# A change to a kernel

A Trainium2 kernel in Tile. Each change is traced through the code before it is run; then its result is given, and at the end why.

## The inputs

From the reference program:

~~~python
D_MODEL = 1024
BATCH = 1
SEQ = 256
DEPTH = 1
MEM_LEN = 256
HEAD_DIM = 64
MIX_WIDTH = D_MODEL
DA_WIDTH = MIX_WIDTH // 2
SB_WIDTH = MIX_WIDTH - DA_WIDTH
DA_HEADS = DA_WIDTH // (2 * HEAD_DIM)
DA_V = 2 * HEAD_DIM
SB_HEADS = SB_WIDTH // HEAD_DIM
DA_Q_COLS = DA_HEADS * 2 * HEAD_DIM
DA_K_COLS = DA_HEADS * 2 * HEAD_DIM
DA_V_COLS = DA_HEADS * DA_V
SB_COLS = SB_HEADS * HEAD_DIM
IN_COLS = DA_Q_COLS + DA_K_COLS + DA_V_COLS + 3 * SB_COLS
ROT_DIM = HEAD_DIM // 4
ROPE_THETA = 500000.0
X_HEADS = 4
X_HEAD_DIM = D_MODEL // X_HEADS
D_FF = 4 * D_MODEL
Q_BLOCK = 128
EPS = 1e-6
ROPE_THETA_2 = 10000.0
NORM_EPS = 1e-6
NEG = -1e30
NSA_HEADS = 12
NSA_KV_GROUPS = 3
NSA_HPG = NSA_HEADS // NSA_KV_GROUPS
CMP_BLOCK = 32
CMP_STRIDE = 16
CMP_HIDDEN = 256
SLC_BLOCK = 64
SLC_TOPK = 16
WIN_SIZE = 512
SLC_Q_BLOCK = 64
WIN_Q_BLOCK = 128
DIL_PAIRS = ((128, 1), (512, 4), (2048, 16))
DIL_GROUPS = len(DIL_PAIRS)
DIL_HPG = 4
DIL_HEADS = DIL_GROUPS * DIL_HPG
def setup_inputs(seed=0):
    out = dict(first_inputs(seed))
    for name, value in second_inputs(seed + 1).items():
        if name != "x":
            out[name + "_2"] = value
    return out
def setup_inputs(seed=0):
    import zlib
    import numpy as np
    out = dict(_drawn_inputs(seed))
    spreads = {}
    factors = {'lambda_k1': 3.127,
     'lambda_q2': 3.306,
     'g_subln': 4.834,
     'g_cross': 8.0,
     'g_mem': 8.0,
     'g_mlp': 3.211,
     'norm1_g_2': 7.557,
     'q_norm_a_2': 8.0,
     'k_norm_cmp_2': 8.0,
     'k_norm_slc_2': 8.0,
     'k_norm_win_2': 8.0,
     'cmp_k_pos_2': 5.913,
     'q_norm_b_2': 8.0,
     'k_norm_b_2': 8.0,
     'norm2_g_2': 8.825,
     'cmp_v_pos_2': 6.064}
    for name, (base, spread) in spreads.items():
        noise = np.random.default_rng([zlib.crc32(name.encode()), seed]).standard_normal(out[name].shape)
        drawn = base * np.exp(spread * noise) if base else spread * noise
        out[name] = __import__('jax').numpy.asarray(drawn.astype(out[name].dtype))
    for name, factor in factors.items():
        out[name] = (out[name] * factor).astype(out[name].dtype)
    return out
~~~

## The kernel

This version passes the check below. Parts that the changes do not touch are left out, as marked.

~~~python
import math
from contextlib import ExitStack
import numpy as np
import concourse.bass as bass
import concourse.tile as tile
from concourse import mybir
F32 = mybir.dt.float32
F32R = mybir.dt.float32r
I32 = mybir.dt.int32
AF = mybir.ActivationFunctionType
ALU = mybir.AluOpType
AX = mybir.AxisListType
PSUM = bass.MemoryType.PSUM
P = 128
T = 256
NT = 2
D = 1024
KC = 8
HD = 64
FF = 4096
EPS = 1e-6
BIG = 1e30
NCMP = 15
DA_H = 4
SB_H = 8
X_H = 4
NSA_H = 12
NSA_G = 3
DIL = ((128, 1), (512, 4), (2048, 16))
LAM_INIT = 0.8 - 0.6 * math.exp(-0.3 * 0)
MAIN_SET = "natural_log_exp_and_others"
GAINS = ("g_mix", "g_cross", "g_mem", "g_mlp", "g_final", "norm1_g_2", "norm2_g_2")
HEAD_GAINS = ("q_norm_a_2", "k_norm_slc_2", "k_norm_win_2", "q_norm_b_2", "k_norm_b_2", "k_norm_cmp_2")
WEIGHTS = ("w_in", "w_out", "w_xq", "w_xkv", "w_xo", "w_up", "w_down", "w_in_2", "cmp_k_w1_2", "cmp_k_w2_2",
           "cmp_v_w1_2", "cmp_v_w2_2", "w_o_a_2", "w_o_b_2", "w_out_2", "w_up_2", "w_down_2")
def shape_constants():
# ... lines 37 to 59 left out
    def cs(pos):
        ang = (pos.astype(np.float32)[:, None] * inv2[None, :]).astype(np.float32).astype(np.float64)
        return np.stack([np.cos(ang), np.sin(ang)], 1).astype(np.float32)
    c["rope2"] = np.ascontiguousarray(cs(np.arange(T)).reshape(NT, P, 2, half).transpose(1, 0, 2, 3))
    cc = np.minimum(cend, T - 1)
    c["ropec"] = np.tile(cs(cc), (NSA_G, 1, 1))
# ... lines 66 to 69 left out
def two_pi_pieces():
    rest, out = 2 * math.pi, []
    for _ in range(4):
        e = math.floor(math.log2(rest)) - 6
        p = math.floor(rest / 2.0 ** e) * 2.0 ** e
        out.append(p)
        rest -= p
    out.append(rest)
    return out
FILL_KEYS, FILL_SCORES, FILL_VALUES, FILL_DIL_SCORES, FILL_DIL_VALUES = 4, 1.5, 1, 2, 1
TRANSPOSE_DELAY = 2
LAST_PIECES = ((0, 1), (2, 3), (4, 5), (6,), (7,))
class Filler:
    def __init__(self, *gens):
        self.gens, self.debt = list(gens), 0.0
    def fill(self, work):
        self.debt += work
        while self.debt > 0 and self.gens:
            try:
                self.debt -= next(self.gens[0])
            except StopIteration:
                self.gens.pop(0)
        if not self.gens:
            self.debt = 0.0
    def flush(self):
        self.fill(1e9)
def run(gen):
    for _ in gen:
        pass
PAIR = (slice(0, 64), slice(64, 128))
class Builder:
    def __init__(self, ctx, tc, I, O):
        self.tc, self.nc, self.I, self.O = tc, tc.nc, I, O
        tp = lambda name, bufs, **kw: ctx.enter_context(tc.tile_pool(name=name, bufs=bufs, **kw))
        self.cp = tp("const", 1)
        self.sp = tp("main", 1)
        self.wp = tp("weights", 1)
        self.ps = tp("psum", 1, space=PSUM)
        self.n = 0
        self.dma = None
        self.z_read = []
        self.pt_made = None
    CLASSES = ((32, "c0", 28), (256, "c1", 7), (512, "c2", 7), (816, "c3", 7), (2048, "c8", 8))
    def both(self, i, earlier):
        for e in earlier:
            self.after(i, e, mybir.DependencyClass.Sync)
    def after(self, later, earlier, how=mybir.DependencyClass.NoSync):
        self.tc.add_manual_dep(later.ins, earlier.ins.name, mybir.DependencyInfo(
            how, mybir.DependencyReason.DATA), reason="table order")
    def with_tables(self, name, before, calls):
        nc = self.nc
        pre = nc.scalar.preload_act_table_set(name)
        self.after(pre, before)
        for call in calls:
            i = call()
            self.after(i, pre)
            pre = i
        self.after(nc.scalar.preload_act_table_set(MAIN_SET), pre)
    def t(self, shape, tag, bufs=None, dt=F32, pool=None):
        self.n += 1
        name = f"{tag}_{self.n}"
        if bufs is None:
            n = int(np.prod(shape[1:]))
            _, tag, bufs = next(c for c in self.CLASSES if c[0] >= n)
        return (pool or self.sp).tile(list(shape), dt, name=name, tag=tag, bufs=bufs)
    def G(self, shape=(P, 512)):
        return self.t(shape, "G", 3, pool=self.ps)
    def Z(self, shape=(P, 512)):
        return self.t(shape, "Z", 2, pool=self.ps)
    def X(self, shape=(P, 512)):
        return self.t(shape, "X", 2, pool=self.ps)
    def Oo(self, shape=(P, 512)):
        return self.t(shape, "O", 1, pool=self.ps)
    def const(self, name, shape, dt=F32, src=None, temp=None, eng=None):
        t = self.t(shape, temp, self.NP if temp == "p" else None) if temp else self.cp.tile(
            shape, dt, name="c_" + name)
        i = (eng or self.nc.sync).dma_start(t, self.I[name] if src is None else src)
        if self.dma is not None:
            self.after(i, self.dma)
        return t
    NRAW, NPART, NP = 6, 8, 10
    STEP = 16
    def wunit(self, src, j, n, dmas=1, before=None, hold_lo=None):
        nc = self.nc
        half = -(-j // 2) if n <= 268 or j == 2 else 2
        if j == 6:
            half = 4
        raws = []
        nh = -(-j // half)
        dmas = max(1, dmas // nh)
        for h in range(nh):
            k0, k1 = h * half, min(j, (h + 1) * half)
            raws.append(self.t([P, k1 - k0, n], "wraw", self.NRAW, pool=self.wp))
            for i in range(dmas):
                j0, j1 = k0 + i * (k1 - k0) // dmas, k0 + (i + 1) * (k1 - k0) // dmas
                if before:
                    before(h * dmas + i)
                self.dma = nc.sync.dma_start(raws[h][:, j0 - k0:j1 - k0], src[:, j0:j1])
        parts = {}
        rows, cols = (2, n) if n <= 268 else (1, n // max(1, n // 512))
        for j0 in range(0, j, rows):
            for c0 in range(0, n, cols):
                hi, lo = [self.t([P, 512 + self.STEP], tag, self.NPART, F32R, self.wp)[:, :rows * cols].rearrange(
                    "p (r c) -> p r c", r=rows) for tag in ("whi", "wlo")]
                h = j0 // half
                r = raws[h][:, j0 - h * half:j0 - h * half + rows, c0:c0 + cols]
                nc.scalar.activation(hi, r, AF.Copy)
                i = nc.vector.tensor_tensor(out=lo, in0=r, in1=hi, op=ALU.subtract)
                if hold_lo is not None:
                    self.after(i, hold_lo)
                parts[j0 // rows, c0 // cols] = hi, lo
        def get(k, c0=0, c1=n):
            b = c0 // cols
            return tuple(a[:, k % rows, c0 - b * cols:c1 - b * cols] for a in parts[k // rows, b])
        return get
    def wcols_ahead(self, w, c0):
        nc, n = self.nc, 256
        src = w[:, c0:c0 + n].rearrange("(k p) n -> p k n", p=P)
        raw = []
        for i in range(2):
            raw.append(self.t([P, 4, n], "wraw", self.NRAW, pool=self.wp))
            nc.sync.dma_start(raw[i], src[:, 4 * i:4 * i + 4])
        hi = self.t([P, KC, n], "wbh", dt=F32R)
        lo = self.t([P, KC, n], "wbl", dt=F32R)
        for j in range(0, KC, 2):
            self.split1(hi[:, j:j + 2], lo[:, j:j + 2], raw[j // 4][:, j % 4:j % 4 + 2])
        return lambda k, c0=0, c1=n: (hi[:, k, c0:c1], lo[:, k, c0:c1])
    def wcols(self, w, c0, n=256, dmas=1, before=None):
        return self.wunit(w[:, c0:c0 + n].rearrange("(k p) n -> p k n", p=P), KC, n, dmas, before)
    def wrows(self, w, r0, nr=2, hold_lo=None):
        return self.wunit(w[r0 * P:(r0 + nr) * P, :].rearrange("(k p) n -> p k n", p=P), nr, D, hold_lo=hold_lo)
    def mm3(self, out, w, x, first, last):
        mm = self.nc.tensor.matmul
        mm(out, w[0], x[0], start=first, stop=False, skip_group_check=True)
        mm(out, w[1], x[0], start=False, stop=False, skip_group_check=True)
        mm(out, w[0], x[1], start=False, stop=last, skip_group_check=True)
    def act(self, chunk, gain=None, nk=KC):
        nc = self.nc
        hi = self.t([P, nk, T], "acth", dt=F32R)
        lo = self.t([P, nk, T], "actl", dt=F32R)
        self.split(hi, lo, chunk, gain, range(nk))
        return hi, lo
    def split(self, hi, lo, chunk, gain, ks):
        for k in ks:
            self.split1(hi[:, k], lo[:, k], chunk(k), None if gain is None else gain[:, k:k + 1])
    def split1(self, hi, lo, c, g=None, scale=None):
        nc = self.nc
        if g is None and scale is None:
            nc.scalar.activation(hi, c, AF.Copy)
            return nc.vector.tensor_tensor(out=lo, in0=c, in1=hi, op=ALU.subtract)
        else:
            s = g if g is not None else scale
            nc.scalar.activation(hi, c, AF.Copy, scale=s)
            nc.vector.scalar_tensor_tensor(out=lo, in0=c, scalar=s, in1=hi, op0=ALU.mult, op1=ALU.subtract)
    def gemm_t(self, units, x, outs=None, nm=2, where=None, nk=KC):
        if outs is None:
            outs = []
        outs += [(where or self.G)((P, 2, T)) for _ in units]
        for k in range(nk):
            for u, o in zip(units, outs[-len(units):]):
                for m in range(nm):
                    self.mm3(o[:, m], u(k, m * P, m * P + P), (x[0][:, k], x[1][:, k]),
                             first=(k == 0 and m == 0), last=(k == nk - 1))
                yield 0.327 * nm
    def gemm_n(self, u, x, n, outs, where=None):
# ... lines 235 to 241 left out
        for k in range(KC):
# ... lines 243 to 249 left out
            yield 0.00256 * n
    def acc_new(self, other=False):
        banks = (self.G, self.G, self.G, self.Oo) if other else (self.Z, self.X, self.Z, self.X)
        return [b((P, 2, T)) for b in banks]
    def acc_add(self, acc, w, j, x, first, last, ms=range(KC), late=False):
        if late:
            mm = self.nc.tensor.matmul
            for m in ms:
                wj = w(j, m * P, m * P + P)
                mm(acc[m // 2][:, m % 2], wj[0], x[0], start=(first and m % 2 == 0), stop=False, skip_group_check=True)
                mm(acc[m // 2][:, m % 2], wj[1], x[0], start=False, stop=False, skip_group_check=True)
            for m in ms:
                wj = w(j, m * P, m * P + P)
                mm(acc[m // 2][:, m % 2], wj[0], x[1], start=False, stop=False, skip_group_check=True)
            return
        for m in ms:
            self.mm3(acc[m // 2][:, m % 2], w(j, m * P, m * P + P), x, first=(first and m % 2 == 0), last=last)
    def sumsq(self, x, gain2=None, square=None, whole=False):
        nc = self.nc
        acc = self.t([P, T], "ss")
# ... lines 270 to 288 left out
        return accs if gain2 is None else (accs, [acc2[:, 0], acc2[:, 1]])
    def rsqrt(self, out, in_, scale):
        nc = self.nc
        v = self.t(list(out.shape), "rsv")
        y = self.t(list(out.shape), "rsy")
        nc.vector.tensor_scalar(out=v, in0=in_, scalar1=scale, scalar2=EPS, op0=ALU.mult, op1=ALU.add)
        nc.scalar.activation(y, v, AF.Ln)
        nc.scalar.activation(y, y, AF.Exp, scale=-0.5)
        nc.vector.scalar_tensor_tensor(out=v, in0=v, scalar=-0.5, in1=y, op0=ALU.mult, op1=ALU.mult)
        nc.vector.tensor_tensor(out=v, in0=v, in1=y, op=ALU.mult)
        nc.vector.scalar_tensor_tensor(out=out, in0=v, scalar=1.5, in1=y, op0=ALU.add, op1=ALU.mult)
# ... lines 300 to 318 left out
    def row(self, r, tag, after=None):
        ps = self.Oo()
        d = self.t([P, NT, P], "diag")
        for tt in range(NT):
            self.nc.vector.tensor_scalar(out=d[:, tt], in0=self.ident, scalar1=r[:, tt:tt + 1], scalar2=None,
                                         op0=ALU.mult)
        i = self.nc.tensor.matmul(ps[:, :T], self.ones, d.rearrange("p t q -> p (t q)"), start=True, stop=True)
        if after is not None:
            self.after(i, after)
        out = self.t([P, T], tag)
        self.row_copy = self.nc.scalar.activation(out, ps[:, :T], AF.Copy)
        return out
    def rstd_t(self, acc, n, tag):
        ps = self.Oo()
        self.nc.tensor.matmul(ps[:, :T], self.ones, acc, start=True, stop=True)
        r = self.t([P, T], tag)
        self.rsqrt(r, ps[:, :T], 1.0 / n)
        return r
    def transpose(self, out, in_):
        n = in_.shape[0]
        self.mark = self.nc.tensor.transpose(out, in_, self.ident[:n, :n])
    def setup(self):
        nc, I = self.nc, self.I
        nc.scalar.preload_act_table_set(MAIN_SET)
        self.ones = self.cp.tile([P, P], F32, name="ones")
# ... lines 344 to 354 left out
        self.gsub = self.cp.tile([P, 1], F32, name="gsub")
        nc.vector.tensor_scalar(out=self.gsub, in0=gains[:, 56:57], scalar1=1.0 - LAM_INIT, scalar2=None,
                                op0=ALU.mult)
        self.one = self.cp.tile([P, 1], F32, name="one")
        nc.vector.memset(self.one, 1.0)
        self.zero = self.cp.tile([P, 1, 1], F32, name="zero")
        nc.vector.memset(self.zero, 0.0)
        self.nones = self.cp.tile([P, P], F32, name="nones")
        nc.gpsimd.memset(self.nones, -1.0)
    def setup2(self):
        self.tri = self.const("tri", [P, P])
        self.masks = self.const("masks", [P, 4, 256])
        self.lam()
    def rope1(self):
# ... lines 369 to 371 left out
        posf = self.cp.tile([P, NT], F32, name="posf")
        nc.vector.tensor_copy(posf, pos)
        ang = self.cp.tile([P, NT, 8], F32, name="ang")
        n = self.cp.tile([P, NT, 8], F32, name="angn")
# ... lines 376 to 384 left out
        self.sin1 = self.cp.tile([P, NT, 8], F32, name="sin1")
        self.cos1 = self.cp.tile([P, NT, 8], F32, name="cos1")
# ... lines 387 to 393 left out
    def lam(self):
        nc = self.nc
        v = self.const("lambdas", [P, 4, HD], src=self.I["lambdas"].to_broadcast([P, 4, HD]), temp="lv")
        p = self.t([P, 2, HD], "lamp")
        s = self.cp.tile([P, 2], F32, name="lams")
        self.lamb = self.cp.tile([P, 1], F32, name="lamb")
        nc.vector.tensor_tensor(out=p, in0=v[:, 0:4:2], in1=v[:, 1:4:2], op=ALU.mult)
        nc.vector.tensor_reduce(out=s, in_=p, axis=AX.X, op=ALU.add)
        nc.scalar.activation(s, s, AF.Exp)
        nc.vector.tensor_tensor(out=self.lamb, in0=s[:, 0:1], in1=s[:, 1:2], op=ALU.subtract)
        nc.vector.tensor_scalar(out=self.lamb, in0=self.lamb, scalar1=LAM_INIT, scalar2=None, op0=ALU.add)
# ... lines 405 to 410 left out
        rb = r[:, None, :].to_broadcast([P, 2, T])
# ... lines 412 to 461 left out
    def strict(self, x):
        return self.nc.gpsimd.affine_select(out=x, in_=x, pattern=[[1, P]], compare_op=ALU.is_gt, fill=0.0, base=0,
                                     channel_multiplier=-1)
# ... lines 465 to 492 left out
    def da_transposed(self, qk):
        qT, kT = [], []
        for h in range(DA_H):
            if h % 2 == 0:
                q2, k2 = self.t([P, 2, T], "qT"), self.t([P, 2, T], "kT")
            qT.append(q2[:, h % 2])
            kT.append(k2[:, h % 2])
            self.q_pair_t(qT[h], [qk[:, tt, 2 * h:2 * h + 2] for tt in range(NT)])
            self.k_pair_t(kT[h], [qk[:, tt, 8 + 2 * h:10 + 2 * h] for tt in range(NT)])
        return qT, kT
    def q_pair_t(self, out, ins, where=None):
        ps = (where or self.X)()
        for tt, x in enumerate(ins):
            self.transpose(ps[:, tt * P:(tt + 1) * P], x.rearrange("p a d -> p (a d)"))
        self.nc.scalar.activation(out, ps[:, :T], AF.Copy, scale=-0.125)
    def k_pair_t(self, out, ins, where=None):
        ps = (where or self.X)()
        for tt, x in enumerate(ins):
            self.transpose(ps[:, (1 - tt) * P:(2 - tt) * P], x.rearrange("p a d -> p (a d)"))
        self.nc.scalar.activation(out, ps[:, :T], AF.Copy)
    def scores2(self, q, k):
        mm = self.nc.tensor.matmul
        zs = [self.Z(), self.Z()]
        for rs, z in zip(PAIR, zs):
            i = mm(z[:, 0:256], q[rs, P:T], k[rs, 0:256], start=True, stop=True)
            self.both(i, self.z_read)
        for rs, z in zip(PAIR, zs):
            mm(z[:, 256:384], q[rs, 0:P], k[rs, 128:256], start=True, stop=True)
        return zs
    def pv2(self, po, v0, v1, pts, first, last, made=None):
        mm = self.nc.tensor.matmul
        for a, rs in enumerate(PAIR):
            i = mm(po[rs, P:T], v1[a], pts[a][:, 256:384], start=first, stop=False, skip_group_check=True)
            self.both(i, [made or self.pt_made])
        for a, rs in enumerate(PAIR):
            mm(po[rs], v0[a], pts[a][:, 0:256], start=False, stop=last, skip_group_check=True)
    QS = (slice(0, 256), slice(256, 384))
    def masked_min(self, s, z1, z0, mask, m):
        for i, (z, mk) in enumerate(((z1, mask), (z0, mask[:, 0:P]))):
            r = self.nc.vector.tensor_tensor_reduce(out=s[:, self.QS[i]], in0=z, in1=mk, scale=1.0, scalar=3e38,
                                                    op0=ALU.add, op1=ALU.min, accum_out=m[:, i:i + 1])
        self.z_read = [r]
    def exps(self, s, m, sums):
        for i, sl in enumerate(self.QS):
            self.nc.scalar.activation(s[:, sl], s[:, sl], AF.Exp, scale=-1.0, bias=m[:, i:i + 1],
                                      accum_out=sums[:, i:i + 1])
    def scale_rows(self, p, f):
        a, b = self.QS
        self.nc.vector.tensor_scalar(out=p[:, a], in0=p[:, a], scalar1=f[:, 0:1], scalar2=None, op0=ALU.mult)
        self.nc.scalar.activation(p[:, b], p[:, b], AF.Copy, scale=f[:, 1:2])
    def probs_t(self, p):
        ps = self.X()
        self.transpose(ps[:, 0:P], p[:, 256:384])
        self.transpose(ps[:, P:T], p[:, P:T])
        self.transpose(ps[:, T:T + P], p[:, 0:P])
        pt = self.t([P, 384], "pt", 4)
        self.pt_made = self.nc.scalar.activation(pt, ps[:, :384], AF.Copy)
        return pt
    def pv(self, po, v0, v1, pt, first, last):
        mm = self.nc.tensor.matmul
        mm(po[:, P:T], v1, pt[:, 256:384], start=first, stop=False, skip_group_check=True)
        mm(po, v0, pt[:, 0:256], start=False, stop=last, skip_group_check=True)
# ... lines 555 to 576 left out
        po = self.Oo((P, T))
# ... lines 578 to 599 left out
    def rr(self, ss, tag):
        got = []
        def get():
            if not got:
                r = self.rstd_n([ss], D, tag + "n")
                got.extend((self.row(r, tag), r))
            return got
        return get
    def mem_act(self):
# ... lines 609 to 624 left out
        return (hi, lo), [ss]
    def out_rows(self, wsrc, order, x, first, acc=None, evac=None, hold_lo=None, fin=((0, 1), (2, 3), (4, 5), (6, 7))):
        acc = acc or self.acc_new()
        for i, u in enumerate(order):
# ... lines 629 to 640 left out
    def block1(self):
        nc, I = self.nc, self.I
# ... lines 643 to 647 left out
        yc = lambda k: (y[0][:, k], y[1][:, k])
# ... lines 649 to 651 left out
        F = Filler(self.sb_project(act, 1, rr, sb[1]))
# ... lines 653 to 656 left out
        F = Filler(self.da_project(act, rr()[1], da))
# ... lines 658 to 662 left out
        F = Filler(self.mem_project(mact, self.rr(mss, "mrb"), mk, mv))
# ... lines 664 to 678 left out
        def evac(sl, o):
            nc.vector.tensor_tensor(out=h1[:, sl], in0=o, in1=x[:, sl], op=ALU.add)
# ... lines 681 to 683 left out
        nc, I = self.nc, self.I
# ... lines 685 to 692 left out
        def q_out(u):
            nc.vector.scalar_tensor_tensor(out=q[:, 2 * u:2 * u + 2], in0=outs[u], scalar=-1.0 / 16,
                                           in1=rr()[0][:, None, :].to_broadcast([P, 2, T]), op0=ALU.mult, op1=ALU.mult)
# ... lines 696 to 712 left out
        def evac(sl, a):
            nc.vector.tensor_tensor(out=h2[:, sl], in0=a, in1=h[:, sl], op=ALU.add)
# ... lines 715 to 741 left out
        po = self.Oo((P, 2, T))
# ... lines 743 to 752 left out
        def relu2(u, o):
            s = self.t([P, 2, T], "ma")
            t = self.t([P, 2, T], "mt")
            nc.scalar.activation(t, o, AF.Relu)
            nc.vector.scalar_tensor_tensor(out=s, in0=o, scalar=0.0, in1=t, op0=ALU.max, op1=ALU.mult)
            if u % 2 == 0:
                a["tile"] = self.t([P, 2, 2, 2, T], "mhl", dt=F32R)
            hi, lo = a["tile"][:, u % 2, 0], a["tile"][:, u % 2, 1]
            self.split1(hi, lo, s)
            for j in range(2):
                a[2 * u + j] = hi[:, j], lo[:, j]
# ... lines 764 to 768 left out
        acc = None
# ... lines 770 to 781 left out
    def mlp_residual(self, h, out):
        nc = self.nc
        def finish(sl, acc, r2):
            n = sl.stop - sl.start
            t = self.t([P, n, T], "mt", 2)
            nc.vector.tensor_tensor(out=t, in0=acc, in1=r2[:, None, :].to_broadcast([P, n, T]), op=ALU.mult)
            nc.vector.tensor_tensor(out=out[:, sl], in0=t, in1=h[:, sl], op=ALU.add)
        return finish
    def before_block2(self, u):
        if u == 4:
            self.setup_block2()
        w = self.I["w_in_2"]
        if u == 11:
            self.ahead = [self.wcols_ahead(w, 768)]
        if u == 13:
            self.ahead.append(self.wcols_ahead(w, 0))
    def setup_block2(self):
# ... lines 799 to 803 left out
        self.headsel = self.const("headsel", [64, 4])
# ... lines 805 to 809 left out
        for i in range(5):
            r = cp.tile([P, NT, 2, HD], F32, name=f"rt{i}")
# ... lines 812 to 814 left out
        self.rtc = cp.tile([48, 2, HD], F32, name="rtc")
        self.rope_table(self.rtc, hg[0:48, 5], self.ropec)
        self.gg = cp.tile([P, 8], F32, name="gg")
        nc.vector.tensor_tensor(out=self.gg, in0=self.g["g_final"], in1=self.g["norm1_g_2"], op=ALU.mult)
    def rope_table(self, out, g, cs):
        nc, n = self.nc, out.shape[0]
        two = lambda ap: ap.rearrange("p (a b) -> p a b", a=2)
        nc.vector.tensor_tensor(out=two(out[:, 0]), in0=two(g), in1=cs[:, 0, None, :].to_broadcast([n, 2, 32]),
                                op=ALU.mult)
        nc.vector.scalar_tensor_tensor(out=out[:, 1, 0:32], in0=g[:, 32:64], scalar=-1.0, in1=cs[:, 1], op0=ALU.mult,
                                       op1=ALU.mult)
        nc.vector.tensor_tensor(out=out[:, 1, 32:64], in0=g[:, 0:32], in1=cs[:, 1], op=ALU.mult)
# ... lines 827 to 835 left out
        v2 = (lambda ap: ap) if len(dims) == 3 else (lambda ap: ap.rearrange("p (a h) -> p a h", a=dims[1]))
# ... lines 837 to 855 left out
    def blocks(self, kc2, v0, pos):
        nc = self.nc
        bk = self.t([P, 16, 3, 16], "bk")
        nc.gpsimd.memset(bk[:, :, :, NCMP:], 0.0)
        for g in range(3):
            src = kc2[:, v0 + g]
            lo = src[:, 0:240].rearrange("p (c j two) -> p j c two", j=8, two=2)[:, :, :, 0]
            hi = src[:, 16:256].rearrange("p (c j two) -> p j c two", j=8, two=2)[:, :, :, 0]
            for j0, x in ((0, lo), (8, hi)):
                nc.vector.tensor_tensor(out=bk[:, j0:j0 + 8, g, 0:NCMP], in0=x,
                                        in1=pos[:, j0:j0 + 8, None].to_broadcast([P, 8, NCMP]), op=ALU.add)
        return bk.rearrange("p j g c -> p j (g c)")
    def compress(self, b2, w1, res):
        nc = self.nc
        o = self.G()
        for half in range(2):
            w = self.t([P, 8, 256], "cw")
            nc.sync.dma_start(w, w1[half * 1024:(half + 1) * 1024, :].rearrange("(k p) n -> p k n", p=P))
            for k in range(8):
                kk = 8 * half + k
                rs = slice(64 * (k % 2), 64 * (k % 2) + 48)
                nc.tensor.matmul(o[rs, 0:256], b2[:, kk], w[:, k], start=(kk < 2), stop=(kk > 13),
                                 skip_group_check=True)
                yield 0.43
        t = self.t([48, 256], "cmpt")
        x = self.t([48, 256], "cmpx")
        nc.scalar.activation(t, o[64:112, 0:256], AF.Copy)
        nc.vector.tensor_tensor(out=x, in0=o[0:48, 0:256], in1=t, op=ALU.add)
        nc.scalar.activation(t, x, AF.Square)
# ... lines 885 to 892 left out
        g = self.t([P, 2, 48], "cmpg")
        nc.scalar.activation(e, ps[:, 0:96], AF.Exp, scale=-2.0 * math.sqrt(2.0 / math.pi))
        nc.vector.tensor_scalar(out=e, in0=e, scalar1=1.0, scalar2=None, op0=ALU.add)
        nc.vector.reciprocal(out=e, in_=e)
        nc.vector.tensor_tensor(out=g.rearrange("p m c -> p (m c)"), in0=ps[:, 96:192], in1=e, op=ALU.mult)
        res.append(g)
    def nsa_project(self, act, rr, res, q0):
        nc, w = self.nc, self.I["w_in_2"]
        kc2 = self.t([P, 6, T], "kc2")
        o = []
        yield from self.gemm_t([self.ahead[0]], act, o, where=self.Z)
        yield from self.gemm_t([self.wcols(w, 1024, 128)], act, o, 1, self.Z)
        rb, rrn = rr()
        outs = [o[0][:, 0], o[0][:, 1], o[1][:, 0]]
        for i, o in enumerate(outs):
            t = self.t([P, T], "kcs")
            nc.vector.tensor_tensor(out=t, in0=o, in1=rb, op=ALU.mult)
            for a in range(2):
                rs = slice(64 * a, 64 * a + 64)
                nc.scalar.activation(kc2[0:64, 2 * i + a], t[rs], AF.Copy)
                nc.scalar.activation(kc2[64:128, 2 * i + a, 0:255], t[rs, 1:256], AF.Copy)
        nc.gpsimd.memset(kc2[64:128, :, 255:256], 0.0)
        yield from self.nsa_queries(act, rrn, 0, q0, self.ahead[1])
        bs = [self.blocks(kc2, 0, self.pos_k), self.blocks(kc2, 3, self.pos_v)]
        kv = self.t([P, NT, 804], "kv")
        res += [bs, kv]
        for u, n in enumerate((256, 256, 292)):
            o = []
            yield from self.gemm_n(self.wcols(w, 1152 + 256 * u, n), act, n, o, self.X if u == 2 else None)
            for tt in range(NT):
                nc.scalar.activation(kv[:, tt, 256 * u:256 * u + n], o[tt], AF.Copy, scale=rrn[:, tt:tt + 1])
    def nsa_keys(self, kv):
        nc = self.nc
        gate = self.t([P, 3, NSA_H, 2], "gate")
        e = self.t([P, NT, 36], "gatee")
        nc.scalar.activation(e, kv[:, :, 768:804], AF.Exp, scale=-1.0)
        nc.vector.tensor_scalar(out=e, in0=e, scalar1=1.0, scalar2=None, op0=ALU.add)
        for tt in range(NT):
            nc.vector.reciprocal(out=gate[:, :, :, 1 - tt], in_=e[:, tt].rearrange("p (h b) -> p b h", b=3))
        kn = [self.t([P, 6, 2, HD], "kn") for _ in range(NT)]
        xs = [kv[:, tt, 0:768].rearrange("p (a b) -> p a b", b=384)[:, :, 0:192].rearrange("p a (h d) -> p a h d", d=HD)
              for tt in range(NT)]
        self.norm_rope_k(xs, kn)
        kts = self.t([P, 3, 256], "kts")
        ktw = self.t([P, 3, 256], "ktw")
        def transposed():
            for g in range(3):
                for dst, h in ((kts, g), (ktw, 3 + g)):
                    self.k_pair_t(dst[:, g, 0:256], [kn[tt][:, h] for tt in range(NT)])
            return kts, ktw, gate
        return transposed
    def cmp_keys(self, hk, hv):
        nc, mm = self.nc, self.nc.tensor.matmul
        o = self.Oo()
        for m in range(2):
            mm(o[0:48, 0:HD], hk[:, m], self.w2k[:, m], start=(m == 0), stop=(m == 1))
        kc = self.t([48, 1, HD], "kcn")
        nc.scalar.activation(kc[:, 0], o[0:48, 0:HD], AF.Copy)
        kcn = self.t([48, 1, 2, HD], "kcd")
        self.norm_rope([kc], lambda tt, i: self.rtc[:, i], [kcn[:, :, 0]], 1)
        nc.vector.tensor_copy(kcn[:, :, 1], kcn[:, :, 0])
        ps = self.X()
        self.transpose(ps[:, 0:48], kcn.rearrange("p a b d -> p (a b d)"))
        kct = self.t([P, NSA_G, 2, 16], "kct")
        nc.gpsimd.memset(kct, 0.0)
        for a in range(2):
            rs = slice(64 * a, 64 * a + 64)
            nc.scalar.activation(kct[rs, :, a], ps[rs, 0:48].rearrange("p (g c) -> p g c", c=16), AF.Copy)
        rep = self.t([P, 2, 3, 4, 16], "hvrep")
        for m in range(2):
            nc.vector.tensor_copy(rep[:, m], hv[:, m].rearrange("p (g c) -> p g c", c=16)[:, :, None, :].to_broadcast(
                [P, 3, 4, 16]))
        o = self.Oo()
        for g in range(3):
            for m in range(2):
                mm(o[0:64, g * HD:(g + 1) * HD], rep[:, m, g].rearrange("p r c -> p (r c)"), self.w2v[:, m],
                   start=(m == 0), stop=(m == 1))
        vx = self.t([P, 3, 4, HD], "vx")
        nc.gpsimd.memset(vx[64:128], 0.0)
        ov = o[0:64, 0:192].rearrange("p (g d) -> p g d", d=HD)
        for h in range(4):
            nc.scalar.activation(vx[0:64, :, h], ov, AF.Copy, scale=self.headsel[:, h:h + 1])
        return kct, vx
    def norm_rope_k(self, xs, kn):
        nc = self.nc
        sq = self.t([P, NT, 6 * HD], "nsq")
        ss = self.t([P, NT, 6], "nss")
        rs = self.t([P, NT, 6], "nrs")
        for tt, x in enumerate(xs):
            nc.scalar.activation(sq[:, tt].rearrange("p (a h d) -> p a h d", a=2, d=HD), x, AF.Square)
        nc.vector.tensor_reduce(out=ss, in_=sq.rearrange("p t (h d) -> p t h d", d=HD), axis=AX.X, op=ALU.add)
        self.rsqrt(rs, ss, 1.0 / HD)
        for tt, x in enumerate(xs):
            xn = sq[:, tt].rearrange("p (a h d) -> p a h d", a=2, d=HD)
            nc.vector.tensor_tensor(out=xn, in0=x, in1=rs[:, tt].rearrange("p (a h) -> p a h", a=2)[
                :, :, :, None].to_broadcast([P, 2, 3, HD]), op=ALU.mult)
            b = self.t([P, 6, HD], "nrb", 2)
            for j in range(2):
                tab = self.rt[1 + j][:, tt]
                hs = slice(3 * j, 3 * j + 3)
                for i in range(2):
                    o, f = slice(32 * i, 32 * i + 32), slice(32 - 32 * i, 64 - 32 * i)
                    nc.gpsimd.tensor_tensor(out=b[:, hs, o], in0=xn[:, j, :, f],
                                            in1=tab[:, 1, None, o].to_broadcast([P, 3, 32]), op=ALU.mult)
                nc.vector.tensor_tensor(out=xn[:, j], in0=xn[:, j], in1=tab[:, 0, None, :].to_broadcast([P, 3, HD]),
                                        op=ALU.mult)
            x6 = sq[:, tt].rearrange("p (h d) -> p h d", d=HD)
            for i in range(2):
                nc.vector.tensor_tensor(out=kn[tt][:, :, i], in0=x6, in1=b, op=ALU.add)
    def nsa_queries(self, act, rrn, g, res, w=None):
        nc = self.nc
        q = self.t([P, NT, 4, HD], "qn")
        o = []
        yield from self.gemm_n(w or self.wcols(self.I["w_in_2"], 256 * g), act, 256, o)
        for tt in range(NT):
            nc.scalar.activation(q[:, tt], o[tt], AF.Copy, scale=rrn[:, tt:tt + 1])
        qs = [q[:, tt] for tt in range(NT)]
        self.norm_rope(qs, lambda tt, i: self.rt[0][:, tt, i], qs, 4)
        qt = self.t([P, 2, T], "qt")
        res += [qt, q]
    def nsa_queries_t(self, qt, q):
        for c in range(2):
            self.q_pair_t(qt[:, c], [q[:, tt, 2 * c:2 * c + 2] for tt in range(NT)])
    def nsa_cmp(self, g, qt, kct, gate):
        nc, R = self.nc, 4
        cz = self.t([P, R, 2, 16], "cz")
        z = self.Z((P, 2, 2, 2, 16))
        for c in range(2):
            for i in range(2):
                nc.tensor.matmul(z[:, c, i], qt[:, c, (1 - i) * P:(2 - i) * P], kct[:, g], start=(c == 0 and i == 0),
                                 stop=True, skip_group_check=True)
        for c in range(2):
# ... lines 1025 to 1031 left out
        nc.vector.tensor_tensor(out=cz3, in0=cz3, in1=mb, op=ALU.subtract)
        nc.scalar.activation(cz, cz, AF.Exp, scale=-1.0)
        sc = self.t([P, R, 2], "mx")
        nc.vector.tensor_reduce(out=sc, in_=cz, axis=AX.X, op=ALU.add)
# ... lines 1036 to 1043 left out
    def nsa_cmp_t(self, pc):
        pct = self.t([P, T], "pct")
        self.nc.gpsimd.memset(pct[64:128], 0.0)
        ps = self.X()
        for i in range(2):
            self.transpose(ps[0:64, (1 - i) * P:(2 - i) * P], pc[:, i].rearrange("p r c -> p (r c)"))
        self.nc.scalar.activation(pct[0:64], ps[0:64, :T], AF.Copy)
        return pct
    def nsa_scores(self, g, c, qt, kts, ktw, gate, F, work):
        nc = self.nc
        sums = self.t([P, 2, 2, 2], "sum")
        ps_ = {}
        for b, kt in enumerate((kts, ktw)):
            for a, z in enumerate(self.scores2(qt[:, c], kt[:, g])):
                s = self.t([P, 384], "p", self.NP)
                m = self.t([P, 2], "mx")
                self.masked_min(s, z[:, 0:256], z[:, 256:384], self.masks[:, 0], m)
                self.exps(s, m, sums[:, b, a])
                ps_[a, b] = s
            F.fill(2 * work)
        f = self.t([P, 2, 2, 2], "rec")
        nc.vector.reciprocal(out=f, in_=sums)
        h = 4 * g + 2 * c
        nc.vector.tensor_tensor(out=f, in0=f, in1=gate[:, 1:3, h:h + 2], op=ALU.mult)
        return ps_, f
    def nsa_values(self, g, c, ps_, f, kv, vx, pct, y, F, work):
        po = self.Oo((P, T))
        for b in range(2):
            for a in range(2):
                self.scale_rows(ps_[a, b], f[:, b, a])
            pts = [self.probs_t(ps_[a, b]) for a in range(2)]
            if b == 0:
                self.nc.tensor.matmul(po, vx[:, g, 2 * c:2 * c + 2].rearrange("p a d -> p (a d)"), pct, start=True,
                                      stop=False, skip_group_check=True)
            F.fill(2 * work)
            vs = slice(192 + 384 * b + HD * g, 192 + 384 * b + HD * g + HD)
            self.pv2(po, [kv[:, 0, vs]] * 2, [kv[:, 1, vs]] * 2, pts, False, b == 1)
        self.split1(*y, po)
    def dil_project(self, act, rrn, res):
        nc, w = self.nc, self.I["w_dil"]
        nat, late = [], []
        def transposed(n, i):
            xt = self.t([P, 3, T], "dxt")
            for g in range(3):
                (self.q_pair_t, self.k_pair_t)[i](xt[:, g], [nat[n][:, tt, 2 * g:2 * g + 2] for tt in range(NT)])
                yield 0.4
            nat[n] = xt
        for u in range(9):
            o = []
            while 384 * len(nat) < 256 * (u + 1):
                nat.append(self.t([P, NT, 6, HD], "dn"))
            yield from self.gemm_n(self.wcols(w, 256 * u), act, 256, o)
            c = 256 * u
            while c < 256 * (u + 1):
                e = min(256 * (u + 1), (c // 384 + 1) * 384)
                x = nat[c // 384].rearrange("p t h d -> p t (h d)")
                for tt in range(NT):
                    nc.scalar.activation(x[:, tt, c % 384:c % 384 + e - c], o[tt][:, c - 256 * u:e - 256 * u], AF.Copy,
                                         scale=rrn[:, tt:tt + 1])
                i, pair = c // 384 % 3, c // 1152
                if e % 384 == 0 and i < 2:
                    xs = [nat[c // 384][:, tt] for tt in range(NT)]
                    self.norm_rope(xs, lambda tt, j: self.rt[3 + i][:, tt, j], xs, 6)
                    late.append((u + TRANSPOSE_DELAY, transposed(c // 384, i)))
                c = e
            while late and late[0][0] <= u:
                yield from late.pop(0)[1]
            if u >= 4 and 0 not in res and len(late) <= (u > 4):
                res[0] = nat[0:3]
        for _, g in late:
            yield from g
        res[1] = nat[3:6]
    def dil_scores(self, qt, kt, F, work, between=None):
        nc = self.nc
        ms = [self.t([P, 3, 2], "mx") for _ in range(2)]
        ss = [[], []]
        for g in range(3):
            if between:
                between(g)
            for a, z in enumerate(self.scores2(qt[:, g], kt[:, g])):
                s = self.t([P, 384], "p", self.NP)
                self.masked_min(s, z[:, 0:256], z[:, 256:384], self.masks[:, 1 + g], ms[a][:, g])
                ss[a].append(s)
            F.fill(2 * work)
        fs = []
        for a in range(2):
            m = self.t([P, 2], "mx")
            nc.vector.tensor_reduce(out=m, in_=ms[a].rearrange("p g i -> p i g"), axis=AX.X, op=ALU.min)
            sums = self.t([P, 3, 2], "sum")
            for g in range(3):
                self.exps(ss[a][g], m, sums[:, g])
            f = self.t([P, 2], "rec")
            nc.vector.tensor_reduce(out=f, in_=sums.rearrange("p g i -> p i g"), axis=AX.X, op=ALU.add)
            nc.vector.reciprocal(out=f, in_=f)
            fs.append(f)
        return ss, fs
    def dil_values(self, po, ss, fs, v, F, work):
        nc = self.nc
        ds = [self.t([P, NT, P], "diag") for _ in range(2)]
        for d, f in zip(ds, fs):
            for tt in range(NT):
                made = nc.gpsimd.tensor_scalar(out=d[:, tt], in0=self.ident, scalar1=f[:, 1 - tt:2 - tt],
                                               scalar2=None, op0=ALU.mult)
        for g in range(3):
            pts = [self.probs_t(ss[a][g]) for a in range(2)]
            F.fill(2 * work)
            vs = [v[:, :, 2 * g + a] for a in range(2)]
            self.pv2(po[:, 0], [x[:, 0] for x in vs], [x[:, 1] for x in vs], pts, g == 0, g == 2)
            if g < 2:
                yield
        for rs, d in zip(PAIR, ds):
            i = nc.tensor.matmul(po[rs, 1], self.ones[:, 0:64], d.rearrange("p t q -> p (t q)"), start=True, stop=True,
                                 skip_group_check=True)
            self.both(i, [made])
    def gate_project(self, act, rb, base, gates):
        nc = self.nc
        g = self.t([P, KC, T], "gm")
        gates.append(g)
        for u in range(4):
            o = []
            yield from self.gemm_t([self.wcols(self.I["w_in_2"], base + 256 * u)], act, o)
            s = g[:, 2 * u:2 * u + 2]
            nc.vector.tensor_tensor(out=s, in0=o[0], in1=rb[:, None, :].to_broadcast([P, 2, T]), op=ALU.mult)
            nc.scalar.activation(s, s, AF.Exp, scale=-1.0)
            nc.gpsimd.tensor_scalar(out=s, in0=s, scalar1=2.0 ** 63, scalar2=None, op0=ALU.min)
            nc.scalar.activation(s, s, AF.Ln, bias=self.one)
            nc.scalar.activation(s, s, AF.Exp, scale=-1.0)
    def first_mixer_out(self, y, gates):
        nc = self.nc
        for u in range(4):
            o = []
            w = self.wunit(self.I["w_o_a_2"][:, 256 * u:256 * u + 256].rearrange("(k p) n -> p k n", p=P), 6, 256)
            yield from self.gemm_t([w], y, o, nk=6)
            g = gates[0][:, 2 * u:2 * u + 2]
            nc.vector.tensor_tensor(out=g, in0=g, in1=o[0], op=ALU.mult)
    def block2(self, h):
        nc, I = self.nc, self.I
        hc = lambda k: h[:, k]
        act = self.act(hc, self.gg)
        ss, ss2 = self.sumsq(h, self.g["g_final"])
        rf, rrn = self.rstd_n([ss, ss2], D, "rrn")
        rb = self.row(rrn, "rb")
        rr = lambda: (rb, rrn)
        res = []
        qs = [[], [], []]
        run(self.nsa_project(act, rr, res, qs[0]))
        bs, kv = res
        hk, hv = [], []
        keys = self.nsa_keys(kv)
        F = Filler(self.nsa_queries(act, rrn, 1, qs[1]), self.compress(bs[0], I["cmp_k_w1_2"], hk),
                   self.nsa_queries(act, rrn, 2, qs[2]), self.compress(bs[1], I["cmp_v_w1_2"], hv))
        F.fill(FILL_KEYS)
        kts, ktw, gate = keys()
        F.fill(FILL_KEYS)
        self.nsa_queries_t(*qs[0])
        F.fill(1)
        y = (self.t([P, KC, T], "acth", dt=F32R), self.t([P, KC, T], "actl", dt=F32R))
        yc = lambda k: (y[0][:, k], y[1][:, k])
        dil, gates = {}, []
        sc, pct = {}, {}
        sc[0, 0] = self.nsa_scores(0, 0, qs[0][0], kts, ktw, gate, F, FILL_SCORES)
        sc[0, 1] = self.nsa_scores(0, 1, qs[0][0], kts, ktw, gate, F, FILL_SCORES)
        F.flush()
        F = Filler(self.gate_project(act, rb, 4260, gates), self.dil_project(act, rrn, dil),
                   self.gate_project(act, rb, 5284, gates))
        kct, vx = self.cmp_keys(hk[0], hv[0])
        F.fill(2)
        pc = self.nsa_cmp(0, qs[0][0], kct, gate)
        for g in range(NSA_G):
            if g + 1 < NSA_G:
                self.nsa_queries_t(*qs[g + 1])
            F.fill(1)
            pct = self.nsa_cmp_t(pc)
            for c in range(2):
                self.nsa_values(g, c, *sc.pop((g, c)), kv, vx, pct, yc(2 * g + c), F, FILL_VALUES)
                if g + 1 < NSA_G:
                    sc[g + 1, c] = self.nsa_scores(g + 1, c, qs[g + 1][0], kts, ktw, gate, F, FILL_SCORES)
                    if c == 0:
                        pc = self.nsa_cmp(g + 1, qs[g + 1][0], kct, gate)
                elif c == 0:
                    while 0 not in dil:
                        F.fill(1.0)
                    sc[0] = self.dil_scores(*dil[0][:2], F, FILL_DIL_SCORES)
        F.gens.append(self.first_mixer_out(y, gates))
        for pair in range(2):
            po = self.Oo((P, 2, T))
            values = self.dil_values(po, *sc.pop(pair), dil[pair][2], F, FILL_DIL_VALUES)
            if pair == 0:
                while 1 not in dil:
                    F.fill(1.0)
                sc[1] = self.dil_scores(*dil[1][:2], F, FILL_DIL_SCORES, lambda g: next(values, None))
            run(values)
            t = self.t([P, T], "dy")
            nc.scalar.activation(t, po[:, 1], AF.Copy)
            nc.vector.tensor_tensor(out=t, in0=po[:, 0], in1=t, op=ALU.mult)
            self.split1(*yc(6 + pair), t)
        F.flush()
        mx = (self.t([P, KC, T], "acth", dt=F32R), self.t([P, KC, T], "actl", dt=F32R))
        pins = []
        def evac_b(mp, o):
            sl = slice(2 * mp, 2 * mp + 2)
            g = gates[1][:, sl]
            a = nc.vector.tensor_tensor(out=g, in0=g, in1=o, op=ALU.mult)
            b = nc.vector.tensor_tensor(out=g, in0=g, in1=gates[0][:, sl], op=ALU.add)
            pins.append((a, b, self.split1(mx[0][:, sl], mx[1][:, sl], g)))
        acc = self.acc_new(True)
        w = self.wrows(I["w_o_b_2"], 0)
        for mp in range(4):
            for j in range(2):
                self.acc_add(acc, w, j, yc(6 + j), j == 0, j == 1, (2 * mp, 2 * mp + 1))
            evac_b(mp, acc[mp])
        order = [pins[i][j] for i, j in ((0, 0), (0, 1), (1, 0), (1, 1), (0, 2), (2, 0), (2, 1), (1, 2),
                                             (3, 0), (3, 1), (2, 2), (3, 2))]
        for x, y in zip(order, order[1:]):
            self.after(y, x)
        rf = self.row(rf, "rf", self.mark)
        for k in range(KC):
            i = nc.vector.scalar_tensor_tensor(out=h[:, k], in0=h[:, k], scalar=self.g["g_final"][:, k:k + 1],
                                               in1=rf, op0=ALU.mult, op1=ALU.mult)
            self.after(i, pins[3][2])
        x3 = self.t([P, KC, T], "h")
        def evac(sl, o):
            nc.vector.tensor_tensor(out=x3[:, sl], in0=o, in1=h[:, sl], op=ALU.add)
        self.out_rows(I["w_out_2"], range(4), lambda k: (mx[0][:, k], mx[1][:, k]), True, evac=evac, hold_lo=pins[0][2])
        return x3
    def out_residual(self, h, out):
        nc = self.nc
        def finish(sl, acc, r2):
            n = sl.stop - sl.start
            t = self.t([P, n, T], "mt")
            nc.vector.tensor_tensor(out=t, in0=acc, in1=r2[:, None, :].to_broadcast([P, n, T]), op=ALU.mult)
            nc.vector.tensor_tensor(out=t, in0=t, in1=h[:, sl], op=ALU.add)
            nc.sync.dma_start(out.rearrange("(k p) t -> p k t", p=P)[:, sl], t)
        return finish
def build(tc, I, O):
    with ExitStack() as ctx:
        b = Builder(ctx, tc, I, O)
        b.setup()
        h2 = b.block1()
        h3 = b.t([P, KC, T], "h")
        b.mlp(h2, b.g["g_mlp"], I["w_up"], I["w_down"], b.mlp_residual(h2, h3), b.before_block2)
        x3 = b.block2(h3)
        b.mlp(x3, b.g["norm2_g_2"], I["w_up_2"], I["w_down_2"], b.out_residual(x3, O["out"]))
def layout(inputs):
    a = {n: np.asarray(inputs[n]) for n in inputs}
    f = lambda x: np.ascontiguousarray(x)
    out = {n: f(a[n][0]) for n in WEIGHTS}
    out["w_dil"] = f(a["w_in_2"][0][:, 1956:4260].reshape(D, 3, 3, 2, P).transpose(0, 3, 1, 2, 4).reshape(D, 2304))
# ... lines 1292 to 1301 left out
def kernel(**inputs):
    import concourse.bacc as bacc
    from concourse.bass_utils import run_bass_kernel_spmd
    nc = bacc.Bacc("TRN2", target_bir_lowering=False, num_devices=1)
    arrays = layout(inputs)
    ins = {n: nc.dram_tensor(n, a.shape, mybir.dt.from_np(a.dtype), kind="ExternalInput").ap()
           for n, a in arrays.items()}
    out = nc.dram_tensor("out", (D, T), F32, kind="ExternalOutput").ap()
    with tile.TileContext(nc, schedule_with_timeline_sim=True) as tc:
        build(tc, ins, {"out": out})
    r = run_bass_kernel_spmd(nc, [arrays], core_ids=[0])
    return np.ascontiguousarray(r.results[0]["out"].T)[None]
~~~

## The check

Each version is built for the chip and then run in the instruction-level simulator with its race detector on. The run must end, and the outputs must be finite and agree with the reference within bounds. A version can fail by a data race, a semaphore race, a deadlock, NaN or inf, wrong values, a read of memory that it has not written, or a refusal by the build. The simulator fills memory that was never written with NaN and refuses most reads of bytes that still belong to an earlier tile. Tile gives a tile its slot at its first write; tiles of one tag take their slots in the order in which the code first writes them, while other ready work may be reordered; a deadlock over slots is found when the kernel is built.

## Change 1, to the kernel above

~~~diff
--- before.py
+++ after.py
@@ -933,8 +933,8 @@
         xs = [kv[:, tt, 0:768].rearrange("p (a b) -> p a b", b=384)[:, :, 0:192].rearrange("p a (h d) -> p a h d", d=HD)
               for tt in range(NT)]
         self.norm_rope_k(xs, kn)
-        kts = self.t([P, 3, 256], "kts")
-        ktw = self.t([P, 3, 256], "ktw")
+        kt2 = self.t([P, 2, 3, 256], "kt2")
+        kts, ktw = kt2[:, 0], kt2[:, 1]
         def transposed():
             for g in range(3):
                 for dst, h in ((kts, g), (ktw, 3 + g)):
@@ -1168,9 +1168,9 @@
             nc.gpsimd.tensor_scalar(out=s, in0=s, scalar1=2.0 ** 63, scalar2=None, op0=ALU.min)
             nc.scalar.activation(s, s, AF.Ln, bias=self.one)
             nc.scalar.activation(s, s, AF.Exp, scale=-1.0)
-    def first_mixer_out(self, y, gates):
-        nc = self.nc
-        for u in range(4):
+    def first_mixer_out(self, y, gates, us):
+        nc = self.nc
+        for u in us:
             o = []
             w = self.wunit(self.I["w_o_a_2"][:, 256 * u:256 * u + 256].rearrange("(k p) n -> p k n", p=P), 6, 256)
             yield from self.gemm_t([w], y, o, nk=6)
@@ -1197,14 +1197,14 @@
         F.fill(FILL_KEYS)
         self.nsa_queries_t(*qs[0])
         F.fill(1)
-        y = (self.t([P, KC, T], "acth", dt=F32R), self.t([P, KC, T], "actl", dt=F32R))
-        yc = lambda k: (y[0][:, k], y[1][:, k])
         dil, gates = {}, []
         sc, pct = {}, {}
         sc[0, 0] = self.nsa_scores(0, 0, qs[0][0], kts, ktw, gate, F, FILL_SCORES)
         sc[0, 1] = self.nsa_scores(0, 1, qs[0][0], kts, ktw, gate, F, FILL_SCORES)
         F.flush()
-        F = Filler(self.gate_project(act, rb, 4260, gates), self.dil_project(act, rrn, dil),
+        y = (self.t([P, KC, T], "acth", dt=F32R), self.t([P, KC, T], "actl", dt=F32R))
+        yc = lambda k: (y[0][:, k], y[1][:, k])
+        F = Filler(self.dil_project(act, rrn, dil), self.gate_project(act, rb, 4260, gates),
                    self.gate_project(act, rb, 5284, gates))
         kct, vx = self.cmp_keys(hk[0], hv[0])
         F.fill(2)
@@ -1224,7 +1224,7 @@
                     while 0 not in dil:
                         F.fill(1.0)
                     sc[0] = self.dil_scores(*dil[0][:2], F, FILL_DIL_SCORES)
-        F.gens.append(self.first_mixer_out(y, gates))
+        F.gens.append(self.first_mixer_out(y, gates, range(3)))
         for pair in range(2):
             po = self.Oo((P, 2, T))
             values = self.dil_values(po, *sc.pop(pair), dil[pair][2], F, FILL_DIL_VALUES)
@@ -1239,7 +1239,7 @@
             self.split1(*yc(6 + pair), t)
         F.flush()
         mx = (self.t([P, KC, T], "acth", dt=F32R), self.t([P, KC, T], "actl", dt=F32R))
-        pins = []
+        pins, y_a = [], y
         def evac_b(mp, o):
             sl = slice(2 * mp, 2 * mp + 2)
             g = gates[1][:, sl]
@@ -1248,10 +1248,12 @@
             pins.append((a, b, self.split1(mx[0][:, sl], mx[1][:, sl], g)))
         acc = self.acc_new(True)
         w = self.wrows(I["w_o_b_2"], 0)
+        self.acc_add(acc, w, 0, yc(6), True, False)
         for mp in range(4):
-            for j in range(2):
-                self.acc_add(acc, w, j, yc(6 + j), j == 0, j == 1, (2 * mp, 2 * mp + 1))
+            self.acc_add(acc, w, 1, yc(7), False, True, (2 * mp, 2 * mp + 1))
             evac_b(mp, acc[mp])
+            if mp == 1:
+                run(self.first_mixer_out(y_a, gates, (3,)))
         order = [pins[i][j] for i, j in ((0, 0), (0, 1), (1, 0), (1, 1), (0, 2), (2, 0), (2, 1), (1, 2),
                                              (3, 0), (3, 1), (2, 2), (3, 2))]
         for x, y in zip(order, order[1:]):
~~~

### Trace

1. Hunks in order.
 - `nsa_keys`: two `[P, 3, 256]` tiles become one `kt2` of `[P, 2, 3, 256]`; `kts` and `ktw` are views of it. Touches slot classes c3 and c8.
 - `first_mixer_out`: takes `us`, the columns to do. Touches wraw, whi, wlo, G, `gates[0]`.
 - `block2`: the `y` tiles are created after `F.flush()`; the new filler runs `dil_project` before `gate_project(4260)`. Touches c3, c8, X and G.
 - `first_mixer_out(y, gates, range(3))` in the filler.
 - `pins, y_a = [], y`.
 - Accumulation: row 0 of `w_o_b_2` for all columns first, then row 1 per pair, with unit 3 of `first_mixer_out` run after `evac_b(1)`. Touches G, O, weights.

2. Views of `kt2`. `kt2[:, 0]` is `[P, 3, 256]`, so `dst[:, g, 0:256]` and `kt[:, g]` keep their shapes. `k_pair_t` writes all 256 columns of each of the six rows before `nsa_scores` reads. Every byte that is read is written. Class: `c[0] >= n` with n = 1536 gives `(2048, "c8", 8)`; before, 768 each gave `(816, "c3", 7)`.

3. Class c8 under the extra tile. Live at the mixers: `h`, two act tiles, `kv`, `kt2`, two `y` tiles: 7. The first "gm" makes 8, the second 9. Does the second wait for ever? `kt2` is last read by `nsa_scores(2, 1)`. With `dil_project` first (about 52 units of work) and the first gate after it (about 21), the second gate starts writing near 78, and `nsa_scores(2, 1)` is emitted by 44. `kt2` is free by then, and c8 closes.

4. `y` moved. A slot is taken at the first write, which is `self.split1(*y, po)` in `nsa_values`, in either version. The lambda `yc` reads `y` late, and `for x, y in zip(order, order[1:])` rebinds it only after the last `yc`. `y_a` is bound before. No change in effect.

5. Gate order. `gates.append(g)` runs when each generator starts; 4260 still precedes 5284, so `gates[0]` and `gates[1]` keep their meaning.

6. What does putting `dil_project` first do to class c3? Tiles of 768 elements: `vx` (`[P, 3, 4, HD]`), each "dn" (`[P, NT, 6, HD]`), each "dxt" (`[P, 3, T]`). Seven slots in all.
 `while 384 * len(nat) < 256 * (u + 1)` gives dn0 at u=0, dn1 at u=1, dn2 at u=3, dn3 at u=4, dn4 at u=6, dn5 at u=7.
 Columns finish: dn0 at u=1 (late entry 3), dn1 at u=2 (late 4), dn2 (v, no transpose) at u=4, dn3 at u=5 (late 7), dn4 at u=7 (late 9).
 So dxt0 comes after u=3 and frees dn0, dxt1 after u=4 and frees dn1, dxt2 after u=7.
 In u=7 the column loop writes dn4's end and then dn5's start before `late.pop(0)` runs. At dxt2 the earlier holders are dn2 (values of pair 0), dn3 (being transposed), dn4, dn5, dxt0, dxt1: six, plus `vx` if it is still needed. With `vx` that is seven, and dxt2 is an eighth.

7. Is `vx` still needed, and dxt0 and dxt1 still unread, when dxt2 is emitted? The filler counts it. `gemm_n` yields 0.00256 * 256 = 0.65536 per k, 5.243 per unit; part of its body is left out, but the yield stands in the k loop. `transposed` yields 0.4 three times.
 dil sums: u=3 ends at 20.97, with dxt0 22.17; u=4 27.41, with dxt1 28.61 (then `res[0]`); u=5 33.86; u=6 39.10; u=7's last k 44.34.
 Requested work: `F.fill(2)` 2; g=0: 3, values 5, 7, scores 10, 13, values 15, 17, scores 20, 23; g=1: 24, 28, 34, 38, 44; g=2: `F.fill(1)` 45.
 At 44 the generator has stopped at 44.34. At 45 it resumes: u=7's copies write dn5, dn4's rope is done, then `transposed(3, 0)` yields at 44.74 and at 45.14. Two `q_pair_t` calls into dxt2 are therefore emitted before `nsa_cmp_t(pc)` of g=2, before `nsa_values(2, 0)` and `(2, 1)`, and before `dil_scores` of pair 0.

8. Can dxt2 wait for its slot while the rest goes on? Each of those calls does `ps = (where or self.X)()`, transposes into it, then copies to dxt2. X has two slots. The two PSUM tiles are filled in code order, ahead of the X tile of `nsa_cmp_t`, and neither can be released until its copy into dxt2 runs. The copies wait for a c3 slot.
 Who could release one?
 - `vx`: its last read is the `vx[:, g, 2 * c:2 * c + 2]` matmul of `nsa_values(2, 1)`. For g=2 it needs `pct`, which needs `ps = self.X()` in `nsa_cmp_t`: blocked.
 - dxt0, dxt1: read by `dil_scores` for g = 0, 1, 2. Each g takes two "p" tiles of `NP` = 10. The four of `nsa_scores(2, 0)` and four of `nsa_scores(2, 1)` are held, so g=0 takes the last two and g=1 waits for `nsa_values(2, 0)`, whose `probs_t` needs X: blocked.
 - dn2: read by `dil_values`, after that. dn5 likewise, for pair 1.
 - dn3: needs all three transposes, the third needing an X slot.
 - dn4: its transposes come after dxt2's.
 No holder can let go.

9. Is this ring present before the change? There the gate's 20.93 units come first, so dxt2 starts at 65.27. Pair 0's `res[0]` is reached near 49.5, past the 49 requested, so the `while 0 not in dil` loop adds one unit and the second fill of `nsa_values(2, 1)` requests 66. By then the last `vx` matmul (issued at b == 0) and all of `dil_scores` pair 0 are already emitted, so `vx`, dxt0 and dxt1 become free. The order change is what puts dxt2 ahead of them. Removing `kts` and `ktw` from c3 takes away two holders but still leaves the seven of step 6. `norm_rope` is partly left out; any c3 temporary there can only add pressure.

10. Accumulation hunk, briefly. The row-0 pass opens each bank with `first and m % 2 == 0`; the second half finds its bits cleared and overwrites, then row 1 adds. The Trainium skill's PSUM page describes this idiom of one clearing matmul per bank with disjoint columns. Unit 3's G tile reuses `acc[0]`'s slot, released by `evac_b(0)`. whi holds 4 + 3 = 7 of 8. `gates[0][:, 6:8]` is multiplied before `evac_b(3)` reads it, and the `order` chain closes no ring. Sound.

11. Weighing: values and PSUM use hold up. The c3 class is short by one slot at dxt2, with both X slots held by copies into it, and every release lies behind X. Fill counts are fixed in the code, so the order of first writes does not depend on the schedule. Forecast: the build finds a slot deadlock.

Verdict before the run: it deadlocks (chance of passing: 7 in 100).

### Result

The version deadlocked.

~~~text
DeadlockException: Deadlock detected!
Tile X_1433_7726 (needed by I-7727, InstMatmult from kernel.py::339) is waiting for a slot of tag 'X' of pool 'psum' (bufs=2); all of that tag's slots are held by X_1430_7716, X_1431_7720.
Tile p_1479_7916 (needed by I-7917, InstCustomDveAnt from kernel.py::532) is waiting for a slot of tag 'p' of pool 'main' (bufs=10); all of that tag's slots are held by p_1340_7306, p_1342_7312, p_1358_7373, p_1360_7379, p_1399_7574, p_1401_7580, p_1417_7640, p_1419_7646, p_1459_7843, p_1460_7846.
Tile dxt_1429_7715 (needed by I-7719, InstActivation from kernel.py::507) is waiting for a slot of tag 'c3' of pool 'main' (bufs=7); all of that tag's slots are held by dn_1279_7027, dn_1308_7155, dn_1369_7437, dn_1403_7594, dxt_1304_7142, dxt_1334_7284, vx_1183_6578.
Tile wraw_1710_9210 (needed by I-9211, InstDMACopy from kernel.py::167) is waiting for a slot of tag 'wraw' of pool 'weights' (bufs=6); all of that tag's slots are held by wraw_1673_8980, wraw_1674_8982, wraw_1690_9074, wraw_1691_9076, wraw_1700_9142, wraw_1701_9144.
Tile whi_1677_8988 (needed by I-8990, InstActivation from kernel.py::176) is waiting for a slot of tag 'whi' of pool 'weights' (bufs=8); all of that tag's slots are held by whi_1636_8760, whi_1645_8814, whi_1654_8868, whi_1665_8920, whi_1667_8924, whi_1669_8928, whi_1671_8932, whi_1675_8984.
If the tiles on a line above must be live at the same time, raise bufs= for their tag or give some of them another tag.
  line 1312, in kernel: with tile.TileContext(nc, schedule_with_timeline_sim=True) as tc:
~~~

## Trying a fix

Steps 6 to 8 found it: dxt_1429_7715 is dxt2, waiting on c3 behind four "dn", two "dxt" and vx_1183_6578, while X_1430_7716 and X_1431_7720 block X_1433_7726. The repair can supply dxt2 a slot outside c3; c8 has one before the first "gm".

~~~diff
--- before.py
+++ after.py
@@ -1084,5 +1084,5 @@
         nat, late = [], []
         def transposed(n, i):
-            xt = self.t([P, 3, T], "dxt")
+            xt = self.t([P, 4 if n == 3 else 3, T], "dxt")
             for g in range(3):
                 (self.q_pair_t, self.k_pair_t)[i](xt[:, g], [nat[n][:, tt, 2 * g:2 * g + 2] for tt in range(NT)])
~~~

At 1024 elements dxt2 becomes the eighth c8 holder beside h, two act tiles, kv, kt2 and two y tiles; its copies release X and dn3, leaving c3 room for dxt3. The first "gm" waits for kt2, the second for kv; both are last read earlier in the code. No pool grows and row 3 is never read. Risk remains in left-out temporaries and in the new accumulation order that the deadlock hid. Chance of passing: 80 in 100.

The patched version passed the check.

The run confirms that dxt2 in c8 clears the deadlock and that the new accumulation order passes the check with it; the patched version was not run on a chip. The accumulation hunk was not tested alone, so it is not proven on its own. The patch cures the fault for the check and keeps the new order. It gives up the spare c8 slot: the first "gm" can no longer start beside `kt2`. No second printed place needs it.

## Why change 1 failed

Slots of one tag are taken in the order of first writes, and c3 has seven. A tile may wait for a slot only if some holder's last use can run without that tile and without anything that is released only after the tile is written.

Before the change the first gate's 20.93 units stood ahead of `dil_project`. That placed dxt2 after the last `vx` matmul and after the `dil_scores` of pair 0, so three holders could be released without it.

On a chip. The build stops while the instructions are being ordered, so no program exists and nothing reaches a chip.

The trace in hindsight. The cause was reached as reported, and steps 6 to 8 decided it. Recounted, the work sums 44.34, 44.74 and 45.14 and the requests 44 and 45 hold, as do 65.27 and 66 for the passing kernel. Step 9 leaves `norm_rope` temporaries open; none stands among the seven holders. Step 7 rests partly on the left-out body of `gemm_n`, though its yield is printed. Step 3 closes c8 for the change as made; in the patched version the first "gm" is already the ninth c8 tile. It is first written near 57.2, after the last read of `kt2`, emitted by 44. The second comes near 78.2, after the last read of `kv`, emitted before the request passes 65. Step 10's accumulation changes stand in the patched version too, which passed.

To carry over. When generators in a work filler are reordered, add up their yields against the requested fills and list the holders of each shared slot class at the moment a later tile is first written. The wait is safe only if at least one holder can be released without this tile, without a tile of the same tag that is first written later, and without any slot that is held until this tile is written, such as a PSUM slot of its producers; if every holder's release needs one of these, the build deadlocks.
